# A change to a kernel

A Trainium2 kernel in Tile. Each change is traced through the code before it is run; then its result is given, and at the end why.

## The inputs

From the reference program:

~~~python
D_MODEL = 1024
BATCH = 1
SEQ = 256
DEPTH = 2
D_MIX = D_MODEL
CONV_W = D_MIX // 4
CONV_K = 31
POOL_W = D_MIX // 4
POOL_WINDOWS = (2, 4, 8, 16)
POOL_G = 4
POOL_GW = POOL_W // POOL_G
HEAD_DIM = 64
ATTN_W = D_MIX // 2
N_HEADS = ATTN_W // HEAD_DIM
IDX_HEADS = 4
IDX_DIM = 64
TOPK_MAX = 256
Q_BLOCK = 128
ROPE_THETA = 10000.0
PLE_DIM = 256
EPS = 1e-6
SPLITS = (CONV_W, CONV_W, CONV_W,
          POOL_W, POOL_W,
          ATTN_W, ATTN_W, ATTN_W, ATTN_W,
          IDX_HEADS * IDX_DIM, IDX_DIM, IDX_HEADS)
D_IN = 3 * CONV_W + 2 * POOL_W + 4 * ATTN_W + IDX_HEADS * IDX_DIM + IDX_DIM + IDX_HEADS
CTX_LEN = 256
GRID_W = 64
NEG_INF = -1e30
GLA_HEADS = 6
GLA_DK = 32
GLA_DV = 64
GLA_LOWRANK = 16
GLA_TAU = 16.0
GLA_CHUNK = 16
ROPE_BASE = 10000.0
SC_WIDTH = 256
SC_GROUPS = 4
NA_HEADS = 6
NA_DH = 64
NA_WIN_ROWS = 8
NA_WIN_COLS = 16
FFN_DIM = 2816
GLA_QK = GLA_HEADS * GLA_DK
GLA_V = GLA_HEADS * GLA_DV
NA_W = NA_HEADS * NA_DH
_drawn_inputs = setup_inputs
def setup_inputs(seed=0):
    out = dict(first_inputs(seed))
    for name, value in second_inputs(seed + 1).items():
        if name != "x":
            out[name + "_2"] = value
    return out
def setup_inputs(seed=0):
    import zlib
    import numpy as np
    out = dict(_drawn_inputs(seed))
    spreads = {}
    factors = {'conv_dw_b': 4.73,
     'conv_ln_b': 8.0,
     'conv_pw_b': 5.814,
     'pool_b': 6.271,
     'gla_wg2_fw_2': 2.916,
     'gla_bg_fw_2': 8.0,
     'gla_wg2_bw_2': 2.872,
     'gla_bg_bw_2': 8.0,
     'gla_norm_g_2': 6.386,
     'sc_conv_b_2': 8.0,
     'na_rpb_2': 64.0,
     'ffn_conv_b_2': 7.119,
     'norm_ffn_g_2': 2.962}
    for name, (base, spread) in spreads.items():
        noise = np.random.default_rng([zlib.crc32(name.encode()), seed]).standard_normal(out[name].shape)
        drawn = base * np.exp(spread * noise) if base else spread * noise
        out[name] = __import__('jax').numpy.asarray(drawn.astype(out[name].dtype))
    for name, factor in factors.items():
        out[name] = (out[name] * factor).astype(out[name].dtype)
    return out
~~~

## The kernel

This version passes the check below. Parts that the changes do not touch are left out, as marked.

~~~python
from contextlib import ExitStack
import numpy as np
import concourse.bass as bass
import concourse.tile as tile
from concourse import mybir
F32 = mybir.dt.float32
F32R = mybir.dt.float32r
U32 = mybir.dt.uint32
AF = mybir.ActivationFunctionType
ALU = mybir.AluOpType
AX = mybir.AxisListType
PSUM = bass.MemoryType.PSUM
D = 1024
T = 256
KT = 8
DEPTH = 2
# ... lines 17 to 22 left out
GC = 32
# ... lines 24 to 37 left out
    for k0 in range(0, k, per):
# ... lines 39 to 77 left out
def block1_small(i, a):
    parts = [
# ... lines 80 to 109 left out
        tt, t = np.arange(128)[:, None], np.arange(128)[None, :]
# ... lines 111 to 144 left out
    for half, js in enumerate(up_order()):
# ... lines 146 to 150 left out
def block2_small(i, a):
    cw = a["ffn_conv_w_2"][i]
    parts = [
# ... lines 154 to 186 left out
def consts2():
# ... lines 188 to 197 left out
    for back in range(2):
        m = np.zeros((128, 128 + 2 * nch))
        for i in range(128):
            c0 = i // c * c
# ... lines 202 to 214 left out
    same = j // c == i // c
# ... lines 216 to 222 left out
def layout(a):
    a = {k: np.asarray(v) for k, v in a.items()}
    d = {}
    units = []
# ... lines 227 to 232 left out
    d["units1"] = np.stack(units)
    d["sp1"] = np.stack(sp1)
    d["sw1"] = np.stack([block1_small_w(i, a) for i in range(DEPTH)])
    d["tokb"] = np.stack(tokb)
    d["xT"] = fm(a["x"][0].T, rng(0, T))
    d["pT"] = np.stack([fm(a["p"][i, 0].T, rng(0, T)) for i in range(DEPTH)])
    d["units2"] = np.stack([u for i in range(DEPTH) for u in block2_units(i, a)])
    d["sp2"] = np.stack([block2_small(i, a) for i in range(DEPTH)])
    d["wg2"] = np.stack([gate_weights(i, a) for i in range(DEPTH)])
    d["nab"] = np.stack([na_bias(i, a) for i in range(DEPTH)])
    d["wada"] = a["w_ada_2"].reshape(DEPTH, 8, 128, 6144)
# ... lines 244 to 246 left out
    d["c0"] = consts0()
    d["c1"] = consts1()
    return {k: np.ascontiguousarray(v) for k, v in d.items()}
class Prog:
    def __init__(s, ctx, tc, A, out, dbg=None):
        s.tc, s.nc, s.A, s.out = tc, tc.nc, A, out
        s.dbg = dbg or {}
        s.ctx = ctx
        s.const = ctx.enter_context(tc.tile_pool(name="const", bufs=1))
        s.wp = ctx.enter_context(tc.tile_pool(name="wp", bufs=1))
# ... lines 257 to 263 left out
    def t(s, shape, tag, bufs=1, dt=F32, pool=None):
        return (pool or s.tmp).tile(list(shape), dt, name=s.nm(tag), tag=tag, bufs=bufs)
    def bank(s, tag="ax", bufs=None):
        tag = s.banks.get(tag, tag)
        if not isinstance(tag, str):
            tag, bufs = tag
        return s.ps.tile([128, 512], F32, name=s.nm(tag), tag=tag, bufs=bufs)
    def mm(s, out, lhsT, rhs, start=True, stop=True, **kw):
        s.nc.tensor.matmul(out, lhsT, rhs, start=start, stop=stop, **kw)
    def mm3(s, out, l, r, start, stop):
        s.nc.tensor.matmul(out, l[0], r[0], start=start, stop=False)
        s.nc.tensor.matmul(out, l[0], r[1], start=False, stop=False)
        s.nc.tensor.matmul(out, l[1], r[0], start=False, stop=stop)
    def stt(s, out, a, sc, b, op0, op1):
        s.nc.vector.scalar_tensor_tensor(out, a, sc, b, op0, op1)
    def ts(s, out, a, s1, op0, s2=None, op1=None):
        if s2 is None:
# ... lines 281 to 285 left out
    def a(s, out, in_, func, bias=0.0, scale=1.0, accum=None):
        if accum is None:
            s.nc.scalar.activation(out, in_, func, bias=bias, scale=scale)
        else:
            s.nc.scalar.activation(out, in_, func, bias=bias, scale=scale, accum_out=accum)
    def split(s, hi, lo, src):
        s.nc.scalar.activation(hi, src, AF.Copy)
        s.nc.vector.tensor_sub(lo, src, hi.bitcast(F32))
# ... lines 294 to 298 left out
    def unit(s):
        u, nc = s.u, s.nc
        s.u += 1
        raw = s.wp.tile([128, 1024], F32, name=s.nm("raw"), tag="raw", bufs=4)
        nc.sync.dma_start(raw, s.dram[u])
        hl = s.wp.tile([128, 2, 1024], F32R, name=s.nm("hl"), tag="hl", bufs=s.nhl)
        s.split(hl[:, 0], hl[:, 1], raw)
        return hl
    def add(s, gen, front=False):
# ... lines 308 to 311 left out
    def tick(s, budget=1500.0):
        next(s.fill, None)
        while budget > 0 and s.tasks:
            for g in list(s.tasks):
                try:
                    c = next(g)
                except StopIteration:
                    s.tasks.remove(g)
                    break
                if c is not None:
                    budget -= c
                    break
            else:
                return
    def until(s, d, key):
        while key not in d:
            s.tick(1.0)
    def flush(s):
        while s.tasks:
            next(s.fill, None)
            moved = False
            for g in list(s.tasks):
                try:
                    if next(g) is not None:
# ... lines 336 to 342 left out
    def rstd_cols(s, sums, n, scale, tag="rs", out=None):
        nc = s.nc
        ms = s.t([128, n], tag + "m", 2)
        s.ts(ms, sums, scale, ALU.mult, EPS, ALU.add)
        r = s.t([128, n], tag + "r", 2) if out is None else out
        nc.gpsimd.tensor_tensor(r, ms, s.mhalf[:, :n], ALU.pow)
        return r
    def spread(s, r, n):
        ps = s.bank()
        dg = s.t([128, n, 128], "sq", 2)
        for i in range(n):
            s.ts(dg[:, i], s.ident, r[:, i : i + 1], ALU.mult)
            s.mm(ps[:, i * 128 : i * 128 + 128], s.ones, dg[:, i])
        return ps
    def sumsq_add(s, st, src, n, first, last):
        sq = s.t([128, n * 128], "sq", 2)
        if first:
            st["acc"] = s.t([128, n * 128], "sqa", 1)
            s.a(st["acc"], src, AF.Square)
            return
        s.a(sq, src, AF.Square)
        s.tt(st["acc"], st["acc"], sq, ALU.add)
        if last:
# ... lines 366 to 383 stand in the diff
            nc.sync.dma_start(s.h[:, k : k + 2], xT[:, k : k + 2])
        c0 = s.const.tile([128, 256], F32, name="c0", tag="c0")
        nc.scalar.dma_start(c0, A["c0"])
# ... lines 387 to 393 stand in the diff
        nc.scalar.dma_start(s.x2[:, :, :T], A["ctxT"].rearrange("p (k t) -> p k t", k=KT))
        cc = s.const.tile([128, KT, 2], F32, name="cc", tag="cc")
        nc.scalar.dma_start(cc, A["cc"].rearrange("p (k j) -> p k j", k=KT))
        s.cs = s.const.tile([128, KT, 32], F32, name="cs", tag="cs")
        nc.gpsimd.memset(s.cs, 0.0)
        th = s.const.tile([128, KT, 2], F32, name="cth", tag="cth")
        s.a(th, cc, AF.Tanh, scale=0.5)
        s.ts(cc, cc, 0.5, ALU.mult)
        s.stt(s.cs[:, :, 0:2], th, 1.0, cc, ALU.add, ALU.mult)
        for i in range(DEPTH):
            sp = s.const.tile([128, A["sp2"].shape[2]], F32, name=s.nm("sp2"), tag=f"sp2{i}")
            nc.scalar.dma_start(sp, A["sp2"][i])
            s.sp2.append({n: sp[:, o : o + w] for n, (o, w) in SP2.items()})
    def ada(s, i):
        nc, A = s.nc, s.A
# ... lines 409 to 412 left out
        mod = s.const.tile([128, 48, 2], F32, name=s.nm("mod"), tag=f"mod{i}")
        s.mod.append(mod)
        bias = s.sp2[i]["ada"]
        for rd in range(6):
            ps = s.bank("ada", 1)
            for k in range(KT):
                w = s.t([128, 1024], "wada", 2)
                nc.sync.dma_start(w, A["wada"][i, k, :, rd * 1024 : rd * 1024 + 1024])
                for j in range(4):
                    s.mm(ps[j * 32 : j * 32 + 32, 0:256], s.cs[:, k], w[:, j * 256 : j * 256 + 256],
                         k == 0, k == KT - 1)
                yield 0
            e = s.t([128, 256], "adae", 1)
            s.a(e, ps[:, :256], AF.Copy)
            p2 = s.bank()
            for b in range(2):
                nc.tensor.transpose(p2[:, b * 128 : b * 128 + 128], e[:, b * 128 : b * 128 + 128], s.ident)
            for b in range(2):
                m = slice(rd * 8 + b, rd * 8 + 8, 2)
                s.tt(mod[:, m], p2[:, b * 128 : b * 128 + 128].rearrange("p (j s) -> p j s", s=32)[:, :, 0:2],
                     bias[:, m].unsqueeze(2).to_broadcast([128, 4, 2]), ALU.add)
            yield 0
    def block1(s):
        nc, A = s.nc, s.A
        with ExitStack() as c:
            s.tmp = c.enter_context(s.tc.tile_pool(name="b1", bufs=1))
            s.ps = c.enter_context(s.tc.tile_pool(name="ps1", bufs=1, space=PSUM))
            s.banks = {"mm": ("ax", 7), "ax": ("ax", 7), "ada": ("ada", 1)}
            c1 = s.t([128, 512 + 256 + 12 * 128], "c1")
            s.late = lambda: nc.scalar.dma_start(c1, A["c1"])
            s.cos, s.sin, s.tri = c1[:, 0:256], c1[:, 256:512], c1[:, 512:768]
            s.band = c1[:, 768:].rearrange("p (g j t) -> p g j t", g=4, j=3)
            for i in range(DEPTH):
                s.fill = s.ada(i)
                s.layer1(i)
                for _ in s.fill:
                    pass
            R = s.spread(s.rstd_cols(s.st["ps"][:, 0:2], 2, 1.0 / D), 2)
            s.st = {}
# ... lines 452 to 462 stand in the diff
        s.nc.vector.stream_shuffle(f(sh[:, :n]), f(raw), SHUF)
        cb = s.cos.unsqueeze(1).to_broadcast([128, n, T])
        sb = s.sin.unsqueeze(1).to_broadcast([128, n, T])
        s.tt(raw, raw, cb, ALU.mult)
        s.tt(sh[:, :n], sh[:, :n], sb, ALU.mult)
        s.tt(raw, raw, sh[:, :n], ALU.add)
    def layer1(s, i):
        nc, A = s.nc, s.A
        sp = s.t([128, A["sp1"].shape[2]], "sp1", 2)
        nc.scalar.dma_start(sp, A["sp1"][i])
        P = {n: sp[:, o : o + w] for n, (o, w) in SP1.items()}
        s.P = P
        sw = s.t([128, 640], "sw1", 1)
        nc.scalar.dma_start(sw, A["sw1"][i])
        P["pw"], P["plw"] = sw[:, 0:512], sw[:, 512:640]
        H = {}
        for n in ("b", "lng", "lnb"):
            H[n] = s.t([128, SP1[n][1]], "half" + n, 1)
            s.ts(H[n], P[n], 0.5, ALU.mult)
        tokb = s.t([128, 772], "tokb", 1)
        nc.scalar.dma_start(tokb, A["tokb"][i : i + 1, :].to_broadcast([128, 772]))
        pT = s.t([128, 2, T], "pT", 1)
        nc.scalar.dma_start(pT, A["pT"][i].rearrange("p (k t) -> p k t", k=2))
        pH = s.t([128, 2, T], "pH", 1, F32R)
        pL = s.t([128, 2, T], "pL", 1, F32R)
        h = s.h
        if i == 0:
            s.st = {}
# ... lines 491 to 502 stand in the diff
            j = bi[0]
            bi[0] += 1
            return P["b"][:, j : j + 1], H["b"][:, j : j + 1]
        val = s.t([128, 2, T], "val", 1)
# ... lines 507 to 526 stand in the diff
        us = [s.unit() for _ in range(3)]
        for tt in range(2):
            ps = s.bank("mm", 3)
# ... lines 530 to 540 stand in the diff
        s.add(s.index1(qi, ki, pin, st8), front=True)
        s.add(s.pool1(P, pin, cat, st8))
        qk = []
# ... lines 544 to 550 stand in the diff
            qk.append(raw)
        v = s.t([128, 2, 512], "v", 1)
        pss = [s.bank("mm", 3) for _ in range(2)]
        for uu in range(4):
            hl = s.unit()
            for tt in range(2):
# ... lines 557 to 570 stand in the diff
            s.a(th, ps[:, :T], AF.Tanh, bias=hb, scale=0.5)
            s.a(zh, ps[:, :T], AF.Identity, bias=hb, scale=0.5)
            s.stt(sil[:, j], th, 1.0, zh, ALU.add, ALU.mult)
            if j == 1:
                st8["p"] = sil[:, 0:2]
            if j == 3:
                st8["c"] = sil[:, 2:4]
            if j == 7:
                st8["a"] = sil[:, 4:8]
            s.tick()
# ... lines 581 to 591 stand in the diff
        s.stt(pL, pT, 0.5, pH.bitcast(F32), ALU.mult, ALU.subtract)
        h2 = s.h
# ... lines 594 to 608 stand in the diff
    def conv1(s, i, P, H, u, cat, st8):
        nc = s.nc
        acc = s.t([128, 2, T], "acc", 1)
        for j in range(2):
            s.ts(acc[:, j], u[:, j, 0:T], P["dw"][:, j * CONV_K : j * CONV_K + 1], ALU.mult,
                 P["dwb"][:, j : j + 1], ALU.add)
        for k in range(1, CONV_K):
            for j in range(2):
                c = j * CONV_K + k
                s.stt(acc[:, j], u[:, j, k : k + T], P["dw"][:, c : c + 1], acc[:, j], ALU.mult, ALU.add)
            yield 680
        o256 = s.t([128, 128], "o256", 1)
        s.ts(o256, s.ones, 1.0 / 256, ALU.mult)
        ps = s.bank()
        for j in range(2):
            s.mm(ps[:, :T], o256, acc[:, j], j == 0, j == 1)
        for j in range(2):
            s.tt(acc[:, j], acc[:, j], ps[:, :T], ALU.subtract)
        yield 700
        sq = s.t([128, 2, T], "csq", 1)
        s.a(sq, acc, AF.Square)
        st = s.bank()
        for tt in range(2):
            for j in range(2):
                s.mm(st[:, tt : tt + 1], sq[:, j, tt * 128 : tt * 128 + 128], s.ones[:, 0:1], j == 0, j == 1)
        R = s.spread(s.rstd_cols(st[:, 0:2], 2, 1.0 / 256, "cl"), 2)
        yield 400
        for j in range(2):
            s.tt(acc[:, j], acc[:, j], R[:, :T], ALU.mult)
            th = s.t([128, T], "th", 2)
            s.a(th, acc[:, j], AF.Tanh, bias=H["lnb"][:, j : j + 1], scale=H["lng"][:, j : j + 1])
            s.a(sq[:, j], acc[:, j], AF.Identity, bias=H["lnb"][:, j : j + 1], scale=H["lng"][:, j : j + 1])
            s.stt(sq[:, j], th, 1.0, sq[:, j], ALU.add, ALU.mult)
# ... lines 642 to 644 left out
        pw = P["pw"].rearrange("p (k f) -> p k f", k=2)
        for m in range(2):
            ps = s.bank()
            for j in range(2):
                s.mm(ps[:, :T], pw[:, j, m * 128 : m * 128 + 128], sq[:, j], j == 0, j == 1)
            s.stt(acc[:, m], ps[:, :T], P["pwb"][:, m : m + 1], st8["c"][:, m], ALU.add, ALU.mult)
            s.split(cat[0][:, m], cat[1][:, m], acc[:, m])
            yield 700
    def pool1(s, P, pin, cat, st8):
        for gp in range(2):
            ps = s.bank()
            for gh in range(2):
# ... lines 657 to 659 left out
                s.mm(o[:, 0:128], w[0], s.band[:, g, 0])
                s.mm(o[:, 128:256], w[1], s.band[:, g, 1], True, False)
                s.mm(o[:, 128:256], w[0], s.band[:, g, 2], False, True)
            d = s.t([128, T], "pd", 2)
            s.a(d, ps[:, :T], AF.Copy)
            p2 = [s.bank(), s.bank()]
            y = s.t([128, T], "py", 2)
            for gh in range(2):
                r = slice(gh * 64, gh * 64 + 64)
                s.mm(p2[gh][r, :T], P["plw"][r, gp * 64 : gp * 64 + 64], d[r])
            for gh in range(2):
                r = slice(gh * 64, gh * 64 + 64)
                s.ts(y[r], p2[gh][r, :T], P["plb"][r, gp : gp + 1], ALU.add, P["pls"][r, gp : gp + 1], ALU.mult)
# ... lines 673 to 676 left out
            s.split(cat[0][:, 2 + gp], cat[1][:, 2 + gp], y)
            yield 700
    def index1(s, qi, ki, pin, st8):
        nc = s.nc
        masks = []
        for qt in range(2):
            nk = 128 * (qt + 1)
            qs = slice(qt * 128, qt * 128 + 128)
            sc = s.t([128, T], "isc", 2)
            for hd in range(4):
                r = slice((hd % 2) * 64, (hd % 2) * 64 + 64)
                ps = s.bank()
                s.mm(ps[:, :nk], qi[r, hd // 2, qs], ki[r, 0, :nk])
                rl = s.t([128, T], "irl", 2)
                s.a(rl[:, :nk], ps[:, :nk], AF.Relu, scale=0.125)
                s.stt(sc[:, :nk], rl[:, :nk], pin[:, qt, 256 + hd : 257 + hd],
                      s.tri[:, T - nk :] if hd == 0 else sc[:, :nk], ALU.mult, ALU.add)
# ... lines 694 to 696 left out
            for it in range(TOPK // 8):
                src = sc if it == 0 else wk
                nc.vector.max(m8, src[:, :nk])
                nc.vector.match_replace(wk[:, :nk], m8, src[:, :nk], LOWEST)
                yield 600
            mk = s.t([128, nk], f"imk{qt}", 1)
            s.tt(mk, wk[:, :nk], sc[:, :nk], ALU.not_equal)
# ... lines 704 to 707 left out
    def attn1(s, q, k, v, cat, st8):
# ... lines 709 to 711 left out
        for pr in range(4):
            po = None
            for qt in range(2):
                nk = 128 * (qt + 1)
                qs = slice(qt * 128, qt * 128 + 128)
                S = [s.bank(), s.bank()]
                mx = s.t([128, 2], "amx", 4)
                sm = s.t([128, 2], "asm", 4)
                L = s.t([128, 2, T], "aL", 2)
                for j in range(2):
                    r = slice(j * 64, j * 64 + 64)
                    s.mm(S[j][:, :nk], q[r, pr, qs], k[r, pr, :nk])
                for j in range(2):
                    nc.vector.tensor_tensor_reduce(
                        out=L[:, j, :nk], in0=S[j][:, :nk], in1=st8["m"][qt], scale=0.125, scalar=LOWEST,
                        op0=ALU.add, op1=ALU.max, accum_out=mx[:, j : j + 1])
                s.ts(mx, mx, -1.0, ALU.mult)
                yield 800
                for j in range(2):
                    s.a(L[:, j, :nk], L[:, j, :nk], AF.Exp, bias=mx[:, j : j + 1], accum=sm[:, j : j + 1])
                nc.vector.reciprocal(sm, sm)
                pt = s.bank()
                for j in range(2):
                    s.ts(L[:, j, :nk], L[:, j, :nk], sm[:, j : j + 1], ALU.mult)
# ... lines 736 to 740 left out
                s.a(PT[:, :w], pt[:, :w], AF.Copy)
                if po is None:
                    po = s.bank()
                for j in range(2):
                    hd = pr * 2 + j
                    for kt in range(qt + 1):
                        o = (j * (qt + 1) + kt) * 128
                        s.mm(po[j * 64 : j * 64 + 64, qs], v[:, kt, hd * 64 : hd * 64 + 64], PT[:, o : o + 128],
# ... lines 749 to 754 left out
            s.split(cat[0][:, 4 + pr], cat[1][:, 4 + pr], yc)
            yield 700
    def block2(s):
        nc, A = s.nc, s.A
        with ExitStack() as c:
            s.tmp = c.enter_context(s.tc.tile_pool(name="b2", bufs=1))
            s.ps = c.enter_context(s.tc.tile_pool(name="ps2", bufs=1, space=PSUM))
            s.banks = {"mm": ("mm", 3), "ax": ("ax", 5)}
            c2 = s.t([128, A["c2"].shape[1]], "c2")
            nc.scalar.dma_start(c2, A["c2"])
# ... lines 765 to 767 left out
            s.gm = [c2[:, 512 + i * w : 512 + (i + 1) * w] for i in range(2)]
            o = 512 + 2 * w
            s.gmask = c2[:, o : o + 640].bitcast(U32)
            s.sgn, s.qsc = c2[:, o + 640 : o + 641], c2[:, o + 641 : o + 642]
            s.AT = [s.t([128, 384], f"AT{r}") for r in range(4)]
            for r in range(4):
                nc.gpsimd.memset(s.AT[r], 0.0)
            for i in range(DEPTH):
                s.layer2(i)
            R = s.spread(s.rstd_cols(s.st["ps"][:, 0:2], 2, 1.0 / D), 2)
            for k in range(KT):
# ... lines 779 to 888 stand in the diff
            for u in range(4):
                for t in tp:
# ... lines 891 to 901 stand in the diff
        v = s.big([128, 4, 384])
        glr = s.t([128, 4, 32], "glr", 1, pool=s.mx)
# ... lines 904 to 914 stand in the diff
            s.tt(o[:, T:], o[:, T:], s.cos, ALU.mult)
            s.tt(sh, sh, s.sin, ALU.mult)
            s.tt(o[:, T:], o[:, T:], sh, ALU.add)
            qk[name] = o
            s.tick(2500)
        gw = s.t([33, 384], "wg2", 1, pool=s.mx)
        nc.scalar.dma_start(gw, A["wg2"][i])
        s.add(s.gla(i, P, gw, v, glr, qk, both, c0, st8))
        roped("kA", 0, 128, 1.0)
        roped("B", 0, 128, s.qsc)
        roped("qA", c0, 128, 32.0**-0.5)
        sc = s.t([128, 2, 512], "sco", 1, pool=s.mx)
        ns = n // T
# ... lines 928 to 937 stand in the diff
            vw = lambda ap: ap.rearrange("p (s t) -> p s t", t=T)
            s.tt(pp[:, :ns, 1 : 1 + T], vw(ps[:, :n]), vw(cg[:, :n]), ALU.mult)
            y = s.sl()
            yv = vw(y[:, :n])
            s.a(yv, pp[:, :ns, 1 : 1 + T], AF.Identity, bias=P["scb"][:, j : j + 1], scale=P["scw"][:, 2 + j : 3 + j])
# ... lines 943 to 956 stand in the diff
            s.stt(rs[:, j, c0:], th[:, :n], 1.0, rs[:, j, c0:], ALU.add, ALU.mult)
            s.tick(3000)
        st8["r"] = rs
        nq, nk = [], []
# ... lines 961 to 972 stand in the diff
            s.tick(3500)
# ... lines 974 to 984 stand in the diff
        nch = 128 // GC
        NC = 4 * nch
        tts = [0, 1, 2, 3] if both else [2, 3]
        gt = s.sl()
        nc.gpsimd.memset(gt[32:33], 1.0)
        ps = s.bank()
        for t in range(4):
            nc.tensor.transpose(ps[0:32, t * 128 : t * 128 + 128], glr[:, t], s.ident)
        s.a(gt[0:32], ps[0:32], AF.Copy)
        g, e = s.big([128, 4, 384]), s.big([128, 4, 384])
        for t in range(4):
            ps = s.bank()
            s.mm(ps[:, :384], gt[0:33, t * 128 : t * 128 + 128], gw)
# ... lines 998 to 1000 left out
        s.a(e, e, AF.Exp, scale=-1.0)
        s.a(e, e, AF.Ln, bias=1.0)
        s.tt(g, g, e, ALU.subtract)
# ... lines 1004 to 1011 left out
        for a, (d, off, dup) in enumerate([(0, 0, False), (1, 192, False), (0, 128, True), (1, 320, True)]):
            H = s.t([128, 4, 2 * nch], "gH", 2, pool=mx)
            for tp in ((0, 2) if d == 0 else (0, 2)):
                ps = s.bank()
                for t in (tp, tp + 1):
                    o = slice((t - tp) * w, (t - tp + 1) * w)
                    if dup:
                        for q in range(2):
                            s.mm(ps[q * 64 : q * 64 + 64, o], g[:, t, off : off + 64], s.gm[d])
                    else:
                        s.mm(ps[:, o], g[:, t, off : off + 128], s.gm[d])
                pv = ps[:, : 2 * w].rearrange("p (t w) -> p t w", t=2)
                nc.vector.tensor_copy(H[:, tp : tp + 2], pv[:, :, 128:])
                c = slice(tp * 128, tp * 128 + 256)
                vw = lambda ap: ap.rearrange("p (t w) -> p t w", t=2)
                needq = both or tp == 2
                if not dup:
                    if needq:
                        xq = s.t([128, T], "gx", 2, pool=mx)
                        s.a(vw(xq), pv[:, :, 0:128], AF.Exp)
                        s.tt(Q[a][:, c], qA[:, c], xq, ALU.mult)
                    xk = s.t([128, T], "gx", 2, pool=mx)
                    s.a(vw(xk), pv[:, :, 0:128], AF.Exp, scale=-1.0)
                    s.tt(K[a][:, c], kA[:, c], xk, ALU.mult)
                else:
                    x = s.t([128, T], "gx", 2, pool=mx)
                    s.a(vw(x), pv[:, :, 0:128], AF.Exp, scale=s.sgn)
                    o = slice(d * 64, d * 64 + 64)
# ... lines 1040 to 1044 left out
            D_ = s.t([128, NC], f"gD{a}", 1, pool=mx)
# ... lines 1046 to 1059 left out
        for t in range(4):
            ps = s.bank()
            for a in range(3):
                nc.tensor.transpose(ps[:, a * 128 : a * 128 + 128], K[a][:, t * 128 : t * 128 + 128], s.ident)
            s.a(kt[:, t], ps[:, :384], AF.Copy)
            yield 0
        U = s.t([128, 3, NC, 64], "gU", 1, pool=mx)
        fw = list(range(NC))
        bw = list(range(NC // 2))[::-1] + list(range(NC // 2, NC))[::-1]
        sel = [(0, 0, slice(0, 128)), (2, 0, slice(0, 64)), (1, 1, slice(0, 128)), (2, 1, slice(64, 128))]
        for pos in range(4):
            tb = (1, 0, 3, 2)[pos]
            bk = [s.bank() for _ in range(nch)]
            for c in range(nch):
                rows = slice(c * GC, c * GC + GC)
                for a, d, pr in sel:
                    t = tb if d else pos
                    for hq in range(pr.start // 32, pr.stop // 32):
                        hd = hq if a < 2 else 4 + hq % 2
                        s.mm(bk[c][hq * 32 : hq * 32 + 32, a * 64 : a * 64 + 64],
                             kt[rows, t, a * 128 + hq * 32 : a * 128 + hq * 32 + 32],
                             v[rows, t, hd * 64 : hd * 64 + 64])
            for st in range(nch):
                gs = pos * nch + st
                if gs == NC - 1:
                    break
                for a, d, pr in sel:
                    od = bw if d else fw
                    cur, nx = od[gs], od[gs + 1]
                    kv = bk[cur % nch][pr, a * 64 : a * 64 + 64]
                    if gs == 0:
                        nc.vector.tensor_copy(U[pr, a, nx], kv)
                    else:
                        Da = Dp[a] if a < 2 else Dp[2 + d]
                        s.stt(U[pr, a, nx], U[pr, a, cur], Da[pr, cur : cur + 1], kv, ALU.mult, ALU.add)
# ... lines 1095 to 1099 left out
        for t in tts:
            tc = slice(t * 128, t * 128 + 128)
            for r in range(4):
                ps = s.bank()
                rows = slice(r * 32, r * 32 + 32)
                units = (1, 0, 2) if r < 2 else (0, 1, 2)
                for o, a in enumerate(units):
                    s.mm(ps[:, o * 128 : o * 128 + 128], K[a][rows, tc], Q[a][rows, tc])
                m0 = 256 if r < 2 else 0
# ... lines 1109 to 1123 left out
            with s.tc.manual_schedule(engines={mybir.EngineType.PE}):
                for r in range(4):
                    ps = s.bank()
                    rows = slice(r * 32, r * 32 + 32)
# ... lines 1128 to 1159 left out
    def na(s, i, nq, nk, nv, both, st8):
        nc, A = s.nc, s.A
        mx = s.mx
        out = s.big([128, 3, 512])
        for pr in range(3):
            while len(nq) <= pr or "gla" not in st8:
                yield None
            bias = []
# ... lines 1168 to 1171 left out
            for lat in ((True, False) if both else (True,)):
# ... lines 1173 to 1176 left out
                for qt in range(2):
# ... lines 1178 to 1183 left out
                    sm = s.t([128, 2, 2], "nsm", 2, pool=mx)
# ... lines 1185 to 1203 left out
                    rc = s.t([128, 2], "nrc", 2, pool=mx)
# ... lines 1205 to 1227 left out
def program(ctx, tc, A, out, dbg=None):
# ... lines 1229 to 1250 left out
~~~

## The check

Each version is built for the chip and then run in the instruction-level simulator with its race detector on. The run must end, and the outputs must be finite and agree with the reference within bounds. A version can fail by a data race, a semaphore race, a deadlock, NaN or inf, wrong values, a read of memory that it has not written, or a refusal by the build. The simulator fills memory that was never written with NaN and refuses most reads of bytes that still belong to an earlier tile. Tile gives a tile its slot at its first write; tiles of one tag take their slots in the order in which the code first writes them, while other ready work may be reordered; a deadlock over slots is found when the kernel is built.

## Change 1, to the kernel above

~~~diff
--- before.py
+++ after.py
@@ -366,18 +366,22 @@
             st["ps"] = s.bank()
             for i in range(n):
                 s.mm(st["ps"][:, i : i + 1], st["acc"][:, i * 128 : i * 128 + 128], s.ones[:, 0:1])
-    def mtile(s, X, n=T, c0=0, nk=KT, unit=None, off=0, bank=None, ks=None):
+    def mv(s, e, k, c0, n):
+        if n == 2 * T:
+            return s.xx[:, :, e, k, :]
+        return s.xx[:, c0 // T, e, k, c0 % T : c0 % T + n]
+    def mtile(s, c0, n, unit=None, ks=range(KT)):
         hl = unit if unit is not None else s.unit()
-        ps = bank if bank is not None else s.bank("mm", 3)
-        ks = list(ks or range(nk))
+        ps = s.bank("mm", 3)
+        ks = list(ks)
         for k in ks:
-            w = (hl[:, 0, off + k * 128 : off + k * 128 + 128], hl[:, 1, off + k * 128 : off + k * 128 + 128])
-            s.mm3(ps[:, :n], w, (X[0][:, k, c0 : c0 + n], X[1][:, k, c0 : c0 + n]),
-                  k == ks[0], k == ks[-1])
+            w = [hl[:, e, k * 128 : k * 128 + 128] for e in range(2)]
+            s.mm3(ps[:, :n], w, [s.mv(e, k, c0, n) for e in range(2)], k == ks[0], k == ks[-1])
         return ps
     def setup(s):
         nc, A = s.nc, s.A
         s.x2 = s.const.tile([128, KT, 2 * T], F32, name="x2", tag="x2")
+        s.xx = s.const.tile([128, 2, 2, KT, T], F32R, name="xx", tag="xx")
         s.h = s.x2[:, :, T:]
         xT = A["xT"].rearrange("p (k t) -> p k t", k=KT)
         for k in range(0, KT, 2):
@@ -387,7 +391,6 @@
         s.ident, s.ones = c0[:, 0:128], c0[:, 128:256]
         s.mhalf = s.const.tile([128, 32], F32, name="mhalf", tag="mhalf")
         nc.gpsimd.memset(s.mhalf, -0.5)
-        s.sm = s.ctx.enter_context(s.tc.tile_pool(name="sm", bufs=1))
         s.sp2, s.mod = [], []
     def setup2(s):
         nc, A = s.nc, s.A
@@ -452,11 +455,6 @@
             for k in range(KT):
                 s.stt(s.h[:, k], s.h[:, k], s.P["fin"][:, k : k + 1], R[:, :T], ALU.mult, ALU.mult)
                 s.sumsq_add(s.st, s.h[:, k], 2, k == 0, k == KT - 1)
-            st = {}
-            for k in range(KT):
-                s.sumsq_add(st, s.x2[:, k, :T], 2, k == 0, k == KT - 1)
-            s.rctx = s.sm.tile([128, 2], F32, name="rctx", tag="rctx")
-            s.rstd_cols(st["ps"][:, 0:2], 2, 1.0 / D, out=s.rctx)
     def rope(s, raw, n):
         sh = s.t([128, 4, T], "ropes", 1)
         f = lambda x: x.rearrange("p a t -> p (a t)")
@@ -491,12 +489,11 @@
             for k in range(KT):
                 s.sumsq_add(s.st, h[:, k], 2, k == 0, k == KT - 1)
         R = s.spread(s.rstd_cols(s.st["ps"][:, 0:2], 2, 1.0 / D), 2)
-        X = [s.t([128, KT, T], f"n{j}", 1, F32R) for j in range(2)]
         for k in range(KT):
             n = s.t([128, T], "nf", 2)
             s.stt(n, h[:, k], P["g"][:, k : k + 1], R[:, :T], ALU.mult, ALU.mult)
-            s.split(X[0][:, k], X[1][:, k], n)
-        cat = [s.t([128, KT, T], f"cat{j}", 1, F32R) for j in range(2)]
+            s.split(s.xx[:, 1, 0, k], s.xx[:, 1, 1, k], n)
+        cat = [s.xx[:, 0, e] for e in range(2)]
         st8 = {}
         bi = [0]
         def bias():
@@ -507,20 +504,20 @@
         u = s.t([128, 2, T + CONV_K - 1], "u", 1)
         nc.gpsimd.memset(u[:, :, 0 : CONV_K - 1], 0.0)
         for j in range(2):
-            ps = s.mtile(X)
+            ps = s.mtile(T, T)
             s.a(val[:, j], ps[:, :T], AF.Identity, bias=bias()[1], scale=0.5)
             if i == 0 and j == 0:
                 s.late()
             s.tick()
         for j in range(2):
-            ps = s.mtile(X)
+            ps = s.mtile(T, T)
             th = s.t([128, T], "th", 2)
             s.a(th, ps[:, :T], AF.Tanh, bias=bias()[1], scale=0.5)
             s.stt(u[:, j, CONV_K - 1 :], th, 1.0, val[:, j], ALU.add, ALU.mult)
             s.tick()
         s.add(s.conv1(i, P, H, u, cat, st8))
         ki = s.t([128, 1, T], "ki", 1)
-        ps = s.mtile(X)
+        ps = s.mtile(T, T)
         s.a(ki[:, 0], ps[:, :T], AF.Identity, bias=bias()[0])
         s.rope(ki, 1)
         pin = s.t([128, 2, 260], "pin", 1)
@@ -530,11 +527,11 @@
             for k in range(KT):
                 o = (k % 3) * 260
                 w = [us[k // 3][:, j, o : o + 260] for j in range(2)]
-                s.mm3(ps[:, :260], [x[:, k, tt * 128 : tt * 128 + 128] for x in X], w, k == 0, k == KT - 1)
+                s.mm3(ps[:, :260], [s.mv(e, k, T + tt * 128, 128) for e in range(2)], w, k == 0, k == KT - 1)
             s.tt(pin[:, tt], ps[:, :260], tokb[:, :260], ALU.add)
         qi = s.t([128, 2, T], "qi", 1)
         for j in range(2):
-            ps = s.mtile(X)
+            ps = s.mtile(T, T)
             s.a(qi[:, j], ps[:, :T], AF.Identity, bias=bias()[0])
             s.tick()
         s.rope(qi, 2)
@@ -544,7 +541,7 @@
         for nme in ("q", "k"):
             raw = s.t([128, 4, T], nme + "r", 1)
             for j in range(4):
-                ps = s.mtile(X)
+                ps = s.mtile(T, T)
                 s.a(raw[:, j], ps[:, :T], AF.Identity, bias=bias()[0])
                 s.tick()
             s.rope(raw, 4)
@@ -557,14 +554,14 @@
                 for kk in range(2):
                     k = uu * 2 + kk
                     w = [hl[:, j, kk * 512 : kk * 512 + 512] for j in range(2)]
-                    s.mm3(pss[tt], [x[:, k, tt * 128 : tt * 128 + 128] for x in X], w, k == 0, k == KT - 1)
+                    s.mm3(pss[tt], [s.mv(e, k, T + tt * 128, 128) for e in range(2)], w, k == 0, k == KT - 1)
             s.tick()
         for tt in range(2):
             s.tt(v[:, tt], pss[tt], tokb[:, 260:], ALU.add)
         s.add(s.attn1(qk[0], qk[1], v, cat, st8), front=True)
         sil = s.t([128, 8, T], "sil", 1)
         for j in range(8):
-            ps = s.mtile(X)
+            ps = s.mtile(T, T)
             b, hb = bias()
             zh = s.t([128, T], "zh", 2)
             th = s.t([128, T], "th", 2)
@@ -581,11 +578,10 @@
         s.flush()
         s.dump(f"cat{i}", cat[0].bitcast(F32))
         h1 = s.t([128, KT, T], "sil", 1)
-        Y = [s.t([128, KT, T], f"n{j}", 1, F32R) for j in range(2)]
         for m in range(KT):
-            ps = s.mtile(cat)
+            ps = s.mtile(0, T)
             s.tt(h1[:, m], h[:, m], ps[:, :T], ALU.add)
-            s.split(Y[0][:, m], Y[1][:, m], h1[:, m])
+            s.split(s.xx[:, 1, 0, m], s.xx[:, 1, 1, m], h1[:, m])
             s.tick()
         s.dump(f"h1_{i}", h1)
         s.a(pH, pT, AF.Copy, scale=0.5)
@@ -594,15 +590,23 @@
         pu = [s.unit() for _ in range(2)]
         st = {}
         for m in range(KT):
-            pe = s.mtile([pH, pL], nk=2, unit=pu[m // 4], off=(m % 4) * 256, bank=s.bank())
+            pe = s.bank()
+            for k in range(2):
+                o = (m % 4) * 256 + k * 128
+                s.mm3(pe[:, :T], [pu[m // 4][:, e, o : o + 128] for e in range(2)], [pH[:, k], pL[:, k]], k == 0, k == 1)
             ple = s.t([128, T], "ple", 3)
             s.a(ple, pe[:, :T], AF.Copy)
-            ps = s.mtile(Y)
+            ps = s.mtile(T, T)
             th = s.t([128, T], "th", 2)
             s.a(th, ps[:, :T], AF.Tanh, scale=0.5)
             s.stt(th, th, 1.0, ple, ALU.add, ALU.mult)
             s.tt(h2[:, m], h1[:, m], th, ALU.add)
             s.sumsq_add(st, h2[:, m], 2, m == 0, m == KT - 1)
+            if i == DEPTH - 1 and m == 3:
+                sc = {}
+                for k in range(KT):
+                    s.sumsq_add(sc, s.x2[:, k, :T], 2, k == 0, k == KT - 1)
+                s.norm2(0, 0, s.rstd_cols(sc["ps"][:, 0:2], 2, 1.0 / D, "rc"), 1)
             s.tick()
         s.st = st
         s.dump(f"h2_{i}", h2)
@@ -779,110 +783,121 @@
                 y = s.t([128, T], "nf", 2)
                 s.stt(y, s.x2[:, k, T:], s.sp2[0]["fin"][:, k : k + 1], R[:, :T], ALU.mult, ALU.mult)
                 nc.sync.dma_start(s.out[:, k], y)
-    def norm2(s, i, which, r, both, st=None):
+    def cols(s, j):
+        return slice(0, T) if j else slice(T, 2 * T)
+    def norm2(s, i, which, r, j):
         nc = s.nc
         g = s.sp2[i]["gmix" if which == 0 else "gffn"]
         sh, sc = which * 24, which * 24 + 8
         mod = s.mod[i]
-        t0 = 0 if both else 2
-        R = s.spread(r[:, t0:4], 4 - t0)
-        X = [s.t([128, KT, 2 * T], f"n{j}", 1, F32R) for j in range(2)]
-        A = s.t([128, KT, 2], "modA", 2)
-        for j in range(2):
-            s.stt(A[:, :, j], mod[:, sc : sc + 8, j], 1.0, g, ALU.add, ALU.mult)
+        R = s.spread(r, 2)
+        A = s.t([128, KT], "modA", 2)
+        s.stt(A, mod[:, sc : sc + 8, j], 1.0, g, ALU.add, ALU.mult)
         for k in range(KT):
-            for j in ((1, 0) if both else (0,)):
-                c = slice(0, T) if j else slice(T, 2 * T)
-                rc = slice(c.start - t0 * 128, c.stop - t0 * 128)
-                n = s.t([128, T], "nf", 2)
-                s.stt(n, s.x2[:, k, c], A[:, k, j : j + 1], R[:, rc], ALU.mult, ALU.mult)
-                b = mod[:, sh + k, j : j + 1]
-                s.a(X[0][:, k, c], n, AF.Identity, bias=b)
-                s.stt(X[1][:, k, c], n, b, X[0][:, k, c].bitcast(F32), ALU.add, ALU.subtract)
-        return X
-    def residual(s, i, m, ps, g0, both, c0, st, last):
-        mod = s.mod[i]
-        for j in ((1, 0) if both else (0,)):
-            c = slice(0, T) if j else slice(T, 2 * T)
-            s.stt(s.x2[:, m, c], ps[:, c.start - c0 : c.stop - c0], mod[:, g0 + m, j : j + 1], s.x2[:, m, c],
+            n = s.t([128, T], "nf", 2)
+            s.stt(n, s.x2[:, k, s.cols(j)], A[:, k : k + 1], R[:, :T], ALU.mult, ALU.mult)
+            b = mod[:, sh + k, j : j + 1]
+            hi, lo = s.xx[:, 1 - j, 0, k], s.xx[:, 1 - j, 1, k]
+            s.a(hi, n, AF.Identity, bias=b)
+            s.stt(lo, n, b, hi.bitcast(F32), ALU.add, ALU.subtract)
+    def residual(s, i, m, ps, g0, c0, n, st, last):
+        for j in (1, 0):
+            c = s.cols(j)
+            if c.start < c0 or c.stop > c0 + n:
+                continue
+            s.stt(s.x2[:, m, c], ps[:, c.start - c0 : c.stop - c0], s.mod[i][:, g0 + m, j : j + 1], s.x2[:, m, c],
                   ALU.mult, ALU.add)
-        if last:
-            s.sumsq_add(st, s.x2[:, m, c0:], (2 * T - c0) // 128, m == 0, m == KT - 1)
+            if last:
+                s.sumsq_add(st[j], s.x2[:, m, c], 2, m == 0, m == KT - 1)
+    def rows(s, st):
+        return s.rstd_cols(st["ps"][:, 0:2], 2, 1.0 / D)
+    def parts(s, both, ms, hold):
+        if not both:
+            return [(m, T, T) for m in ms]
+        ms = list(ms)
+        tail = ms[len(ms) - hold :]
+        return ([(m, 0, 2 * T) for m in ms[: len(ms) - hold]] + [(m, 0, T) for m in tail]
+                + [(m, T, T) for m in tail])
     def layer2(s, i):
         nc, A = s.nc, s.A
         both = i < DEPTH - 1
         c0 = 0 if both else T
         n = 2 * T - c0
-        P = s.sp2[i]
-        r = s.t([128, 4], "r4", 2)
         if i == 0:
-            s.rstd_cols(s.st["ps"][:, 0:2], 2, 1.0 / D, out=r[:, 2:4])
-            nc.vector.tensor_copy(r[:, 0:2], s.rctx)
-        else:
-            s.rstd_cols(s.st["ps"][:, 0:4], 4, 1.0 / D, out=r)
-        X = s.norm2(i, 0, r, True)
+            s.norm2(0, 0, s.rows(s.st), 0)
         with ExitStack() as c:
             s.mx = c.enter_context(s.tc.tile_pool(name=s.nm("mx"), bufs=1))
-            cat = s.mixers(i, X, both, c0, n)
-            st = {}
-            for m in range(KT):
-                hl = s.unit()
-                ps = s.bank("mm", 3)
-                s.mtile(cat, n, c0, unit=hl, bank=ps, ks=(3, 4, 0, 1, 2, 5, 6, 7))
-                s.residual(i, m, ps, 16, both, c0, st, True)
-            r2 = s.t([128, 4], "r4", 2)
-            t0 = c0 // 128
-            s.rstd_cols(st["ps"][:, 0 : 4 - t0], 4 - t0, 1.0 / D, out=r2[:, t0:4])
+            s.mixers(i, both, c0, n)
+            st = [{}, {}]
+            hl = {}
+            for m, a, w in s.parts(both, range(KT), 4):
+                if m not in hl:
+                    hl[m] = s.unit()
+                ps = s.mtile(a, w, hl[m], ks=(3, 4, 0, 1, 2, 5, 6, 7))
+                s.residual(i, m, ps, 16, a, w, st, True)
+                if m == KT - 1:
+                    s.norm2(i, 1, s.rows(st[0 if a else 1]), 0 if a else 1)
             s.dump(f"xm{i}", s.x2)
-        Y = s.norm2(i, 1, r2, both)
         with ExitStack() as c:
             s.mx = c.enter_context(s.tc.tile_pool(name=s.nm("ffn"), bufs=1))
-            s.ffn(i, Y, both, c0, n)
+            s.ffn(i, both, c0, n)
         s.dump(f"x{i}", s.x2)
-    def ffn(s, i, X, both, c0, n):
+    def ffn(s, i, both, c0, n):
         nc = s.nc
         P = s.sp2[i]
-        ns = n // T
         view = lambda ap: ap.rearrange("p (s t) -> p s t", t=T)
-        def conv(ps, m):
-            y = s.t([128, 2 * T], "y", 6, pool=s.mx)[:, :n]
-            s.a(y, ps[:, :n], AF.Identity, bias=P["fcb"][:, m : m + 1], scale=P["fcw"][:, 44 + m : 45 + m])
-            pv, yv = view(ps[:, :n]), view(y)
+        def conv(ps, m, w):
+            y = s.t([128, 2 * T], "y", 6, pool=s.mx)[:, :w]
+            s.a(y, ps[:, :w], AF.Identity, bias=P["fcb"][:, m : m + 1], scale=P["fcw"][:, 44 + m : 45 + m])
+            pv, yv = view(ps[:, :w]), view(y)
             s.stt(yv[:, :, 1:], pv[:, :, : T - 1], P["fcw"][:, m : m + 1], yv[:, :, 1:], ALU.mult, ALU.add)
             s.stt(yv[:, :, : T - 1], pv[:, :, 1:], P["fcw"][:, 88 + m : 89 + m], yv[:, :, : T - 1], ALU.mult, ALU.add)
             return y
         hid = {}
-        st = None
+        def pair(j, a, w, units):
+            if j not in hid:
+                hid[j] = s.t([128, 2, 2 * T], "hid", 14, F32R, pool=s.mx)
+            ya = conv(s.mtile(a, w, units[0]), j, w)
+            yb = conv(s.mtile(a, w, units[1]), 22 + j, w)
+            th = s.t([128, 2 * T], "fth", 2, pool=s.mx)[:, :w]
+            s.a(th, ya, AF.Tanh, scale=0.5)
+            s.stt(ya, th, 1.0, ya, ALU.add, ALU.mult)
+            s.stt(ya, ya, 0.5, yb, ALU.mult, ALU.mult)
+            h = hid[j][:, :, a : a + w]
+            s.split(h[:, 0], h[:, 1], ya)
+            s.tick(600)
+        st = [{}, {}]
         for half, js in enumerate(up_order()):
+            js = list(js)
+            if both and half == 0:
+                us = {j: [s.unit(), s.unit()] for j in js[:2]}
+                for a in (0, T):
+                    for j in js[:2]:
+                        pair(j, a, T, us[j])
+                js = js[2:]
             for j in js:
-                ya = conv(s.mtile(X, n, c0), j)
-                yb = conv(s.mtile(X, n, c0), 22 + j)
-                th = s.t([128, 2 * T], "fth", 2, pool=s.mx)[:, :n]
-                s.a(th, ya, AF.Tanh, scale=0.5)
-                s.stt(ya, th, 1.0, ya, ALU.add, ALU.mult)
-                s.stt(ya, ya, 0.5, yb, ALU.mult, ALU.mult)
-                hid[j] = s.t([128, 2, 2 * T], "hid", 14, F32R, pool=s.mx)[:, :, :n]
-                s.split(hid[j][:, 0], hid[j][:, 1], ya)
-                s.tick(600)
-            if half:
-                st = {}
-            hl = None
-            for m in range(KT):
+                pair(j, c0, n, [s.unit(), s.unit()])
+            us = {}
+            for m, a, w in s.parts(both, range(KT), 2 if half else 0):
                 ps = s.bank("mm", 3)
                 for k in range(11):
                     b = m * 11 + k
-                    if b % 8 == 0:
-                        hl = s.unit()
-                    w = [hl[:, e, (b % 8) * 128 : (b % 8) * 128 + 128] for e in range(2)]
+                    if b // 8 not in us:
+                        us[b // 8] = s.unit()
+                    hl = us[b // 8]
+                    wt = [hl[:, e, (b % 8) * 128 : (b % 8) * 128 + 128] for e in range(2)]
                     hk = hid[half * 11 + k]
-                    s.mm3(ps[:, :n], w, [hk[:, e] for e in range(2)], k == 0, k == 10)
-                s.residual(i, m, ps, 40, both, c0, st, bool(half))
-        s.st = st
+                    s.mm3(ps[:, :w], wt, [hk[:, e, a : a + w] for e in range(2)], k == 0, k == 10)
+                s.residual(i, m, ps, 40, a, w, st, bool(half))
+                if half and m == KT - 1 and i < DEPTH - 1:
+                    j = 0 if a else 1
+                    s.norm2(i + 1, 0, s.rows(st[j]), j)
+        s.st = st[0]
     def big(s, shape, dt=F32):
         return s.t(shape, "big", 6, dt, pool=s.mx)
     def sl(s, shape=(128, 512), dt=F32):
         return s.t(list(shape), "sl", 11, dt, pool=s.mx)
-    def tokmajor(s, X, cols, tts, outs):
+    def tokmajor(s, cols, tts, outs):
         us = [s.unit() for _ in range(4)]
         for tp in (tts[0:2], tts[2:4]):
             bk = {t: s.bank("mm", 3) for t in tp}
@@ -891,11 +906,11 @@
                     for kk in range(2):
                         k = 2 * u + kk
                         w = [us[u][:, e, kk * cols : kk * cols + cols] for e in range(2)]
-                        s.mm3(bk[t][:, :cols], [x[:, k, t * 128 : t * 128 + 128] for x in X], w, k == 0, k == KT - 1)
+                        s.mm3(bk[t][:, :cols], [s.mv(e, k, t * 128, 128) for e in range(2)], w, k == 0, k == KT - 1)
             for t in tp:
                 outs(t, bk[t])
             s.tick(2000)
-    def mixers(s, i, X, both, c0, n):
+    def mixers(s, i, both, c0, n):
         nc, A = s.nc, s.A
         P = s.sp2[i]
         st8 = {}
@@ -904,11 +919,11 @@
         def ev(t, bk):
             s.a(v[:, t], bk[:, :384], AF.Copy)
             nc.vector.tensor_copy(glr[:, t], bk[:, 384:416])
-        s.tokmajor(X, 416, [0, 1, 2, 3], ev)
+        s.tokmajor(416, [0, 1, 2, 3], ev)
         qk = {}
         def roped(name, m0, w0, scale):
             o = s.sl()
-            ps = s.mtile(X, 2 * T - m0, m0)
+            ps = s.mtile(m0, 2 * T - m0)
             s.a(o[:, m0:], ps[:, : 2 * T - m0], AF.Copy, scale=scale)
             sh = s.t([128, T], "ropes", 1, pool=s.mx)
             nc.vector.stream_shuffle(sh, o[:, T:], SHUF)
@@ -928,10 +943,10 @@
         W = T + 2
         for j in range(2):
             cg = s.sl()
-            ps = s.mtile(X, n, c0)
+            ps = s.mtile(c0, n)
             s.a(cg[:, :n], ps[:, :n], AF.Copy)
             s.tick(2500)
-            ps = s.mtile(X, n, c0)
+            ps = s.mtile(c0, n)
             pp = s.t([128, 2, W], "scp", 1, pool=s.mx)
             nc.gpsimd.memset(pp[:, :, 0:1], 0.0)
             nc.gpsimd.memset(pp[:, :, W - 1 : W], 0.0)
@@ -943,14 +958,14 @@
             s.stt(yv, pp[:, :ns, 0:T], P["scw"][:, j : j + 1], yv, ALU.mult, ALU.add)
             s.stt(yv, pp[:, :ns, 2:], P["scw"][:, 4 + j : 5 + j], yv, ALU.mult, ALU.add)
             s.tick(1500)
-            ps = s.mtile(X, n, c0)
+            ps = s.mtile(c0, n)
             s.tt(sc[:, j, c0:], y[:, :n], ps[:, :n], ALU.mult)
             s.tick(1500)
         nv = s.big([128, 4, 384])
-        s.tokmajor(X, 384, [0, 1, 2, 3], lambda t, bk: s.a(nv[:, t], bk[:, :384], AF.Copy))
+        s.tokmajor(384, [0, 1, 2, 3], lambda t, bk: s.a(nv[:, t], bk[:, :384], AF.Copy))
         rs = s.big([128, 3, 512])
         for j in range(3):
-            ps = s.mtile(X, n, c0)
+            ps = s.mtile(c0, n)
             th = s.sl()
             s.a(th[:, :n], ps[:, :n], AF.Tanh, scale=0.5)
             s.a(rs[:, j, c0:], ps[:, :n], AF.Copy, scale=0.5)
@@ -961,12 +976,12 @@
         st8["nq"], st8["nk"] = nq, nk
         s.add(s.na(i, nq, nk, nv, both, st8))
         for j in range(3):
-            ps = s.mtile(X, 2 * T, 0)
+            ps = s.mtile(0, 2 * T)
             o = s.sl()
             s.a(o, ps, AF.Copy)
             nk.append(o)
             s.tick(3500)
-            ps = s.mtile(X, n, c0)
+            ps = s.mtile(c0, n)
             o = s.sl()
             s.a(o[:, c0:], ps[:, :n], AF.Copy, scale=0.125)
             nq.append(o)
@@ -974,11 +989,10 @@
             if j == 0:
                 s.until(st8, "gla")
         s.flush()
-        cat = [s.t([128, KT, 2 * T], f"n{j}", 1, F32R) for j in range(2)]
         for src, k0, nt in ((sc, 3, 2), (st8["gla"], 0, 3), (st8["na"], 5, 3)):
-            for j in range(nt):
-                s.split(cat[0][:, k0 + j, c0:], cat[1][:, k0 + j, c0:], src[:, j, c0:])
-        return cat
+            for k in range(nt):
+                for j in ((1, 0) if both else (0,)):
+                    s.split(s.xx[:, 1 - j, 0, k0 + k], s.xx[:, 1 - j, 1, k0 + k], src[:, k, s.cols(j)])
     def gla(s, i, P, gw, v, glr, qk, both, c0, st8):
         nc = s.nc
         mx = s.mx
~~~

### Trace

1. Hunks in order.
- `mv`, `mtile`: matmul operands now come from `s.xx`. Tag `mm` (`ax` in block 1), F32 banks.
- `setup`: adds `xx` [128,2,2,8,256] F32R in `const`. The pool `sm` goes.
- `block1`: the tail that computed `s.rctx` goes.
- `layer1` start: `n0`/`n1` become `xx[:,1]`, `cat0`/`cat1` become `xx[:,0]`.
- `layer1` projections: index changes to `mtile(T, T)` and `mv(e, k, T + tt*128, 128)`.
- `layer1` end: `Y` becomes `xx[:,1]`. The `pe` product is written inline. At `i == 1, m == 3` a second sum of squares `sc` and `norm2(0, 0, ..., 1)` are added (tags `sq`, `sqa`, `rcm`, `rcr`, `modA`, `nf`, bank `ax`).
- `norm2`, `residual`, `rows`, `parts`: one half (context or latent) at a time, with sums of squares per half.
- `layer2`: `st = [{}, {}]`, the last 4 output tiles split by half.
- `ffn`: first two pairs split by half, last 2 tiles split by half, next layer's norm moved in.
- `tokmajor`, `mixers`: operands from `xx`; the final split writes `xx` by half.

2. Space. `xx` takes 2·2·8·256·4 = 32768 bytes per partition. In block 1, `n0`, `n1`, `cat0`, `cat1` took 4·8·256·4 = 32768 bytes. In block 2, `n0` and `n1` took 2·8·512·4 = 32768 bytes. The exchange is even. `modA` in block 1 adds little. The full total cannot be formed from the printed lines.

3. Indexing by `mv`. For `c0 = 256, n = 256` it gives `xx[:, 1, e, k, 0:256]`. For `c0 = T + 128, n = 128` it gives half 1, columns 128:256. For `tokmajor`, t = 0..3 gives halves 0,0,1,1 and offsets 0,128,0,128. For `n = 512` the operand is [128,2,256], 512 columns, the same order as `ps[:, :512]`: context first, latent second. A step of 4096 elements between halves stays in the partition and below 32768. 512 fp32 outputs fill one bank. Whether the builder wants equal ranks on output and moving operand is not shown, so no finding rests on it.

4. Does `xx[:,0]` get overwritten in block 1 while `cat` is needed? The last reads of `cat` are `ps = s.mtile(0, T)` for m = 0..7 in the h1 loop. `norm2(0, 0, ..., 1)` writes `xx[:, 0]` later in the code, in the PLE loop. Tile tracks the write after read on the same tile. Likewise `s.split(s.xx[:, 1, 0, m], ...)` follows the projections that read `xx[:,1]`, and the h1 product reads half 0 only.

5. Is the modulation ready for that early norm? It reads `s.mod[0]` and `s.sp2[0]`. `block1` exhausts `s.ada(0)` by `for _ in s.fill: pass` after layer 0, and the call is inside layer 1. `s.mod[0]` is complete in program order. `x2[:, k, :T]` was loaded by `setup2`, assuming its call (left out) comes before, as the use of `s.sp2[0]` by `ada` requires.

6. The added sum of squares in the PLE loop. The lines of `sumsq_add` are:
`sq = s.t([128, n * 128], "sq", 2)`, `st["acc"] = s.t([128, n * 128], "sqa", 1)`, `s.a(sq, src, AF.Square)`, `s.tt(st["acc"], st["acc"], sq, ALU.add)`.
Tag `sqa` has one slot in pool `b1`. By hand for layer 1:
- m = 0: `st["acc"]`, call it A, is written first and takes the only `sqa` slot.
- m = 1, 2, 3: each writes a `sq` and adds it into A.
- m = 3, then `sc = {}`. k = 0 creates B under `sqa` and writes it by Square. B needs A's slot.
- When is A released? Its accessors include the adds for m = 4..7 and the two matmuls at m = 7 that read `st["acc"]`. All are coded after B.

7. Can later ready work get past B, so that A finishes first? The tag `sq` settles this. It has two slots.
- k = 1: `sq` is written and takes a slot. Its add into B waits for B.
- k = 2: `sq` takes the other slot and its add waits too.
- k = 3: the `sq` write needs a slot held by k = 1 or k = 2.
- m = 4: `sumsq_add(st, h2[:, 4], ...)` needs a `sq` tile too. Tiles of one tag are first written in code order, so it comes behind k = 3..7 of `sc` and behind `dg` of `spread`, which also uses `sq`.
The ring is: A's release waits for the m = 4 add; that waits for its `sq`; that waits for the `sq` of k = 3; that waits for the adds of k = 1, 2 into B; those wait for B's slot, which is A's. No edge depends on timing.

8. Could the `sq` of k = 0 or another pool break the ring? On the first call `sq` is named but never written, so it takes no slot. `s.t` defaults to `s.tmp`, which is `b1` for both chains. `sc` and `st` are separate dicts, so two accumulators really are live. In the version before, the context chain ran in `block1` after the layers. The chain of `s.h` there was coded complete, its matmuls included, before `st = {}` opened the next one. The ring is new.

9. Same question in `layer2`, layer 0. `parts(True, range(8), 4)` gives (0..3, 0, 512), (4..7, 0, 256), (4..7, 256, 256). At m = 0, `residual` runs j = 1 and then j = 0, each with `m == 0` as `first`, so `st[1]["acc"]` and `st[0]["acc"]` both want the single `sqa` slot of `b2`. `st[1]` frees it only after m = 7 of the context part. At m = 1 and m = 2, j = 0 leaves two `sq` tiles pending on an accumulator without a slot. At m = 3, the `sq` of j = 1 gets no slot. This is a second, independent ring; `ffn` repeats it in its second half.

10. Remaining places. `ffn`: the first two pairs take units j0a, j0b, j1a, j1b, the old order of `s.u`. `hid[j]` has both halves written before the down product, and the reads `a : a + w` match. Down tail: m = 6, 7 use blocks 66..87, units 8, 9, 10, fetched once in order through the dict `us`. In `layer2`, four `hl` tiles stay live for the tail; `nhl` is on a left-out line, though `tokmajor` already holds four. `rows(st[0])` for the final norm reads `st["ps"][:, 0:2]`, filled for the latent half at m = 7. With `both` false, `cols(1)` is skipped by `c.start < c0`.

11. Weighing. The indexing, data flow and space of `xx` show no fault. Two live accumulators on the one-slot tag `sqa`, tied to the two-slot tag `sq` by code order, form a cycle at `m == 3` of layer 1 in block 1, on every schedule, and again in block 2. Slot allocation takes place at build, so the forecast is a deadlock reported there, before any value is computed. The smaller uncertainty is a shape check on the three-dimensional moving operand.

Verdict before the run: it deadlocks (chance of passing: 4 in 100).

### Result

The version deadlocked.

~~~text
DeadlockException: Deadlock detected!
Tile sqa794_4741 (needed by I-4742, InstActivation from kernel.py::288) is waiting for a slot of tag 'sqa' of pool 'b1' (bufs=1); all of that tag's slots are held by sqa769_4593.
Tile hl840_4960 (needed by I-4961, InstActivation from kernel.py::292) is waiting for a slot of tag 'hl' of pool 'wp' (bufs=4); all of that tag's slots are held by hl761_4546, hl819_4822, hl826_4868, hl833_4914.
Tile sq797_4749 (needed by I-4750, InstActivation from kernel.py::288) is waiting for a slot of tag 'sq' of pool 'b1' (bufs=2); all of that tag's slots are held by sq795_4743, sq796_4746.
Tile raw886_5125 (needed by I-5126, InstDMACopy from kernel.py::303) is waiting for a slot of tag 'raw' of pool 'wp' (bufs=4); all of that tag's slots are held by raw839_4958, raw880_5110, raw882_5115, raw884_5120.
If the tiles on a line above must be live at the same time, raise bufs= for their tag or give some of them another tag.
  line 1260, in kernel: with tile.TileContext(nc) as tc:
~~~

## Trying a fix

Steps 6, 7 and 9 found it: sqa769_4593 is step 6's A, sqa794_4741 its B, and sq795_4743 and sq796_4746 are step 7's pending squares. The lines for hl and raw follow. The code needs two accumulators live in both blocks, so `sqa` needs two slots.

~~~diff
--- before.py
+++ after.py
@@ -358,5 +358,5 @@
         sq = s.t([128, n * 128], "sq", 2)
         if first:
-            st["acc"] = s.t([128, n * 128], "sqa", 1)
+            st["acc"] = s.t([128, n * 128], "sqa", 2)
             s.a(st["acc"], src, AF.Square)
             return
~~~

Never more than two accumulators are open in code order, so the `sq` ring cannot close. The split tails keep four `hl` tiles live, exactly the four slots. Block 1 pays 1024 bytes per partition more; block 2 pays two slots of 1024 where one of 2048 stood. Left-out tiles hide the block 1 total. A fault in the simulated values, hidden until now, is the other risk, but the traced indexing holds. Chance of passing: 84 in 100.

The patched version passed the check.

The pass confirms the cause and shows that with two slots the ring in `b2` does not close either. The patch cures the fault for the check and gives up none of the overlap; the patched version was not run on a chip. "The split tails keep four `hl` tiles live" holds for `layer2`; the `ffn` tail uses units 8, 9 and 10, three. "one of 2048 stood" fits the kernel before the change; the failing version had 1024.

## Why change 1 failed

The rule comes from the account of Tile under "The check": tiles of one tag are first written in code order, each taking its slot at that write. One `sqa` slot therefore holds one accumulator at a time in a pool, and a second one waits until the first is released. Before the change, the chains in `block1` were coded one after another, and `residual` summed both halves into a single accumulator.

On a chip. The build stops while the instructions are being ordered, so no program exists and nothing reaches a chip.

The trace in hindsight. Steps 6 and 7 decided it, and they hold. Step 9's second ring in `layer2`, and its repeat in `ffn`, were not shown by the failing version, since its message names only the pools `b1` and `wp`. The patched version keeps that interleaving and has two slots for `st[0]` and `st[1]`, so it does not have the ring. Step 10 left `nhl` open; the message shows bufs=4 for `hl`. The doubt about the three-dimensional moving operand is settled for build and simulator, as the patched version keeps it. Step 5 rested on an unseen call of `setup2`. Step 10 names `rows(st[0])` for the final norm; at its end `block2` calls `s.rstd_cols(s.st["ps"][:, 0:2], 2, 1.0 / D)` directly, on the same sums.

To carry over. When a change makes two accumulations of one helper overlap in time, count the live accumulators against `bufs` of their tag. Then check whether pending scratch tiles of the blocked one hold the slots that the running one needs to finish.
